# A change to a kernel

A Trainium2 kernel in Tile. Each change is traced through the code before it is run; then its result is given, and at the end why.

## The inputs

From the reference program:

~~~python
D_MODEL = 2048
BATCH = 1
SEQ = 256
DEPTH = 1
N_MEM = 256
MIX_W = D_MODEL // 2
GLA_HEADS = 4
GLA_DV = MIX_W // GLA_HEADS
GLA_DK = GLA_DV // 2
GLA_RANK = 16
GLA_TAU = 16.0
GLA_CHUNK = 64
SB_HEADS = 8
SB_DH = MIX_W // SB_HEADS
SB_BLOCK = 128
MEM_HEADS = 4
MEM_DH = MIX_W // MEM_HEADS
N_BRANCH = 3
D_FF = int(math.ceil(8 * D_MODEL / 3 / 256) * 256)
EPS = 1e-6
SPLIT_SIZES = [
    GLA_HEADS * GLA_DK,
    GLA_HEADS * GLA_DK,
    GLA_HEADS * GLA_DV,
    GLA_HEADS * GLA_DV,
    GLA_RANK,
    SB_HEADS * SB_DH,
    SB_HEADS * SB_DH,
    SB_HEADS * SB_DH,
    MEM_HEADS * MEM_DH,
    N_BRANCH * D_MODEL,
]
IN_W = int(sum(SPLIT_SIZES))
SPLIT_POINTS = [int(p) for p in np.cumsum(SPLIT_SIZES)[:-1]]
kernel_name = "hybrid_gla_stickbreaking_memxattn_gated"
_drawn_inputs = setup_inputs
def setup_inputs(seed: int = 0) -> dict:
    key = jax.random.key(seed)
    ks = jax.random.split(key, 24)
    L, D = DEPTH, D_MODEL
    def w(k, shape, fan_in):
        return jax.random.normal(k, shape, jnp.float32) * (fan_in ** -0.5)
    def gain(k, shape):
        return 1.0 + 0.02 * jax.random.normal(k, shape, jnp.float32)
    return {
        "x": jax.random.normal(ks[0], (BATCH, SEQ, D), jnp.float32),
        "mem": jax.random.normal(ks[1], (BATCH, N_MEM, D), jnp.float32),
        "attn_norm": gain(ks[2], (L, D)),
        "w_in": w(ks[3], (L, D, IN_W), D),
        "gla_w_a2": w(ks[4], (L, GLA_RANK, GLA_HEADS * GLA_DK), GLA_RANK),
        "gla_b_a": 0.1 * jax.random.normal(ks[5], (L, GLA_HEADS * GLA_DK), jnp.float32),
        "gla_out_norm": gain(ks[6], (L, GLA_DV)),
        "w_br_gla": w(ks[7], (L, GLA_HEADS * GLA_DV, D), GLA_HEADS * GLA_DV),
        "sb_q_norm": gain(ks[8], (L, SB_DH)),
        "sb_k_norm": gain(ks[9], (L, SB_DH)),
        "w_br_sb": w(ks[10], (L, SB_HEADS * SB_DH, D), SB_HEADS * SB_DH),
        "mem_norm": gain(ks[11], (L, D)),
        "w_mem_kv": w(ks[12], (L, D, 2 * MEM_HEADS * MEM_DH), D),
        "mem_q_norm": gain(ks[13], (L, MEM_DH)),
        "mem_k_norm": gain(ks[14], (L, MEM_DH)),
        "w_br_mem": w(ks[15], (L, MEM_HEADS * MEM_DH, D), MEM_HEADS * MEM_DH),
        "w_o": w(ks[16], (L, D, D), D),
        "ffn_norm": gain(ks[17], (L, D)),
        "w_gate_up": w(ks[18], (L, D, 2 * D_FF), D),
        "w_down": w(ks[19], (L, D_FF, D), D_FF),
    }
def setup_inputs(seed=0):
    import zlib
    import numpy as np
    out = dict(_drawn_inputs(seed))
    spreads = {}
    factors = {'attn_norm': 3.408,
     'gla_b_a': 4.056,
     'gla_out_norm': 8.0,
     'sb_q_norm': 29.378,
     'sb_k_norm': 25.3,
     'mem_norm': 8.0,
     'mem_q_norm': 8.0,
     'mem_k_norm': 8.0,
     'ffn_norm': 12.112}
    for name, (base, spread) in spreads.items():
        noise = np.random.default_rng([zlib.crc32(name.encode()), seed]).standard_normal(out[name].shape)
        drawn = base * np.exp(spread * noise) if base else spread * noise
        out[name] = __import__('jax').numpy.asarray(drawn.astype(out[name].dtype))
    for name, factor in factors.items():
        out[name] = (out[name] * factor).astype(out[name].dtype)
    return out
~~~

## The kernel

This version passes the check below. Parts that the changes do not touch are left out, as marked.

~~~python
from contextlib import ExitStack
import numpy as np
import concourse.bass as bass
import concourse.tile as tile
from concourse import mybir
from concourse._compat import with_exitstack
F32 = mybir.dt.float32
F32R = mybir.dt.float32r
I32 = mybir.dt.int32
AF = mybir.ActivationFunctionType
ALU = mybir.AluOpType
AX = mybir.AxisListType
P = 128
T = 256
D = 2048
KD = D // P
NB = 512
KG = 4
MIX = 1024
GH, GDK, GDV, GR, GC = 4, 128, 256, 16, 64
SH, SD = 8, 128
MH, MD = 4, 256
FF = 5632
EPS = 1e-6
TAU = 16.0
SP = KG
PAD = 96
A_GA = 3072
O_GQ, O_GK, O_GV, O_GR, O_SQ = 0, 512, 1024, 2048, 3072
O_SK, O_SV, O_MQ, O_G = O_SQ + MIX, O_SQ + 2 * MIX, O_SQ + 3 * MIX, O_SQ + 4 * MIX
VECS = {
# ... lines 32 to 40 left out
C_ID, C_STRICT, C_CAUSAL = 0, P, 2 * P
C_R = 3 * P
R_LATER, R_ONES, R_TRI, R_REST, R_IND = (P * i for i in range(5))
R_W = R_IND + 2
C_W = C_R + R_W
# ... lines 46 to 58 left out
    scale = [1, 1, 1, 1, 1, 1 / TAU, 1 / TAU, 1 / TAU]
    return np.concatenate([b.astype(np.float32) * np.float32(s) for b, s in zip(blocks, scale)], 1)
@with_exitstack
def trunk(ctx: ExitStack, tc: tile.TileContext, a, out):
    nc = tc.nc
    PS = bass.MemoryType.PSUM
    dve, act, pe = nc.vector, nc.scalar, nc.tensor
    const = ctx.enter_context(tc.tile_pool(name="const", bufs=1))
    IT = 2 * NB
    dram = ctx.enter_context(tc.tile_pool(name="dram", bufs=1, space=bass.MemoryType.DRAM))
    free_raw, splits, turn = [], [], [0]
    def widen(name, raw, w, side="right"):
        pool = tc.alloc_tile_pool(name=name, bufs=1, side=side, reuse_waits="tile")
        free_raw.extend([(pool, raw)] * raw)
        splits.extend([(pool, w)] * w)
        return pool
    def narrow(pool):
        for x in (free_raw, splits):
            x[:] = [y for y in x if y[0] is not pool]
        pool.release()
    pad = tc.alloc_tile_pool(name="pad", bufs=1, side="right")
    pad.tile([P, PAD], F32, name="pad")
    ring1 = widen("ring1", 3, 4)
    gog = tc.alloc_tile_pool(name="gog", bufs=2, side="right")
    small = ctx.enter_context(tc.tile_pool(name="small", bufs=2))
    main = ctx.enter_context(tc.tile_pool(name="main", bufs=1))
    xpool = ctx.enter_context(tc.tile_pool(name="xpool", bufs=1))
    fpool = ctx.enter_context(tc.tile_pool(name="fpool", bufs=1))
    ps = ctx.enter_context(tc.tile_pool(name="ps", bufs=4, space=PS))
    def acc():
        return ps.tile([P, NB], F32, tag="acc", name="acc", bufs=4)
    def tmp():
        return ps.tile([P, NB], F32, tag="tmp", name="tmp", bufs=4)
    background, making = [], set()
    def step():
        while background:
            try:
                return next(background[0])
            except StopIteration:
                background.pop(0)
    def flush():
        while background:
            step()
    def pipelined(stages, n, gap, pause=False):
        for r in range(n + gap * (len(stages) - 1)):
            for i in reversed(range(len(stages))):
                j = r - gap * i
                if 0 <= j < n:
                    stages[i](j)
                    yield
            if pause:
                yield
    def split(hi, lo, src, scale=None):
        if scale is None:
            act.copy(hi, src)
            dve.tensor_tensor(lo, src, hi.bitcast(F32), op=ALU.subtract)
        else:
            act.activation(hi, src, AF.Copy, scale=scale)
            dve.scalar_tensor_tensor(lo, src, scale, hi.bitcast(F32), op0=ALU.mult, op1=ALU.subtract)
    def rsqrt_mean(ss, n, width):
        m = small.tile([P, width], F32, name="rs_m", bufs=4)
        dve.tensor_scalar(m[:], ss, 1.0 / n, EPS, op0=ALU.mult, op1=ALU.add)
        h = small.tile([P, width], I32, name="rs_h", bufs=4)
        dve.tensor_scalar(h[:], m[:].bitcast(I32), 1, None, op0=ALU.logical_shift_right)
        yi = small.tile([P, width], I32, name="rs_i", bufs=4)
        dve.tensor_scalar(yi[:], h[:], float(0x5F3759DF), -1.0, op0=ALU.subtract, op1=ALU.mult)
        y = yi[:].bitcast(F32)
        for k in range(4):
            t = small.tile([P, width], F32, name="rs_t", bufs=4)
            dve.scalar_tensor_tensor(t[:], y, -0.5, y, op0=ALU.mult, op1=ALU.mult)
            dve.tensor_tensor(t[:], t[:], m[:], op=ALU.mult)
            yn = small.tile([P, width], F32, name=f"rs_y{k}", bufs=4)
            dve.scalar_tensor_tensor(yn[:], t[:], 1.5, y, op0=ALU.add, op1=ALU.mult)
            y = yn[:]
        return y
    def loads():
        slot = pool, bufs = free_raw.pop(0)
        return pool.tile([P, KG, NB], F32, tag="raw", name="raw", bufs=bufs), lambda: free_raw.append(slot)
    def parts():
        turn[0] += 1
        pool, n = splits[turn[0] % len(splits)]
        return [pool.tile([P, IT], F32R, tag=f"w{x}", name=f"w{x}", bufs=n) for x in "hl"]
    kit, halves = None, []
    def piece():
        if kit is not None:
            return kit.tile([P, NB], F32, tag="cv", name="cv", bufs=8)
        if not halves:
            two = gog.tile([P, 2, NB], F32, name="two", tag="g_og")
            halves.extend([two[:, 1], two[:, 0]])
        return halves.pop()
    def gemm(xs, w, c0, row0=0, first=(), load=nc.sync.dma_start):
        o = [acc() for _ in range(2)]
        nk = len(xs)
        sizes = list(first)
        sizes += [min(KG, nk - k) for k in range(sum(sizes), nk, KG)]
        k0 = 0
        for n in sizes:
            xp = [x() if callable(x) else x for x in xs[k0 : k0 + n]]
            raw, done = loads()
            r0 = row0 + k0
            load(raw[:, :n], w[c0 // NB, :, r0 : r0 + n])
            for g in range(0, n, 2):
                m = min(2, n - g)
                wh, wl = (x[:].rearrange("p (k n) -> p k n", k=2) for x in parts())
                split(wh[:, :m], wl[:, :m], raw[:, g : g + m])
                if g + m == n:
                    done()
                for t in range(2):
                    s = slice(t * P, (t + 1) * P)
                    for j in range(m):
                        xh, xl = xp[g + j]
                        k = k0 + g + j
                        pe.matmul(o[t][:], xh[:, s], wh[:, j], start=k == 0, stop=False)
                        pe.matmul(o[t][:], xh[:, s], wl[:, j], start=False, stop=False)
                        pe.matmul(o[t][:], xl[:, s], wh[:, j], start=False, stop=k == nk - 1)
                step()
            k0 += n
        return o
    def sgemm(xs, forms, w, blks, p, row0=0, late=False, moved=True):
        nk = len(xs)
        o = {(t, j): acc() for t in range(2) for j in range(2)}
        x0, x1 = tmp(), tmp()
        c, q, loaded, begun = {}, {}, {}, set()
        def load(j, k):
            raw, done = loads()
            n = min(KG, nk - k)
            nc.sync.dma_start(raw[:, :n], w[blks[j], :, row0 + k : row0 + k + n])
            return raw, done
        def mm(dst, xp, wh, wl, last):
            xh, xl = xp
            pe.matmul(dst[:], xh, wh, start=id(dst) not in begun, stop=False, skip_group_check=True)
            begun.add(id(dst))
            pe.matmul(dst[:], xh, wl, start=False, stop=False, skip_group_check=True)
            pe.matmul(dst[:], xl, wh, start=False, stop=last, skip_group_check=True)
        def half(raw, g):
            wh, wl = (x[:].rearrange("p (k n) -> p k n", k=2) for x in parts())
            split(wh, wl, raw[:, g : g + 2])
            return wh, wl
        def prod(dst, left, b, last, *sums):
            for g in range(0, p, 2):
                for to, of in sums:
                    x, y = (q[i][0][:, g : g + 2] for i in (to, of))
                    dve.tensor_tensor(x, x, y, op=ALU.add)
                wh, wl = half(q[b][0], g)
                for i in range(2):
                    mm(dst, left[g + i], wh[:, i], wl[:, i], last and g + i == p - 1)
                step()
        def single(h, t):
            return [[x[:, t * P : (t + 1) * P] for x in xs[h * SP + i]] for i in range(SP)]
        def formed(f):
            return [[x[:, f, i] for x in forms] for i in range(SP)]
        def made():
            while id(forms) in making:
                step()
        def put(at, *src):
            if late or at[0]:
                c[at] = piece()
                dst = c[at][:]
            else:
                dst = o[at][:]
                begun.add(id(o[at]))
            if len(src) == 1:
                act.copy(dst, src[0][:])
            else:
                dve.tensor_tensor(dst, src[0][:], src[1][:], op=ALU.subtract)
        def fetch(i, j, k):
            q[i] = load(j, k)
            loaded.update({(j, k + g): (q[i][0], g, None) for g in range(p, SP, 2)})
        def p1():
            fetch(21, 0, SP)
            prod(x0, single(1, 0), 21, False)
            put((0, 0), x0)
        def p2(last):
            fetch(11, 0, 0)
            prod(o[0, 0], single(0, 0), 11, last)
            if moved and not late:
                nc.gpsimd.dma_start(q[11][0][:, :p], q[21][0][:, :p], accum_op=ALU.add)
        def p3(last):
            if 12 not in q:
                fetch(12, 1, 0)
            prod(o[0, 1], formed(0), 12, last)
        def q4(last):
            prod(o[1, 0], single(0, 1), 11, last, *([] if moved and not late else [(11, 21)]))
        def p5():
            fetch(22, 1, SP)
            prod(x1, formed(1), 21, True, (21, 22))
            c["p5"] = piece()
            act.copy(c["p5"][:], x1[:])
        def p6():
            if 12 not in q:
                fetch(12, 1, 0)
            nc.gpsimd.dma_start(q[22][0][:, :p], q[12][0][:, :p], accum_op=ALU.add)
            prod(x0, formed(2), 21, False, (21, 12))
            put((0, 1), c["p5"], x0)
        def p7():
            prod(x0, formed(3), 22, True)
            put((1, 0), x0)
            put((1, 1), c["p5"], x0)
# ... lines 257 to 282 left out
        for n, (what, *args) in enumerate(seq):
# ... lines 284 to 289 left out
            for j in range(2):
                if j not in gone and (p7,) not in seq[n + 1 :] and not {(0, j), (1, j)} & left:
                    gone.append(j)
                    def result(t, j=j):
                        if (t, j) in c:
                            dve.tensor_tensor(c[t, j][:], o[t, j][:], c[t, j][:], op=ALU.add)
                            return c[t, j][:]
                        return o[t, j][:]
                    yield j, result
    def form_tiles():
        return [fpool.tile([P, 4, SP, P], F32R, name=f"s{x}", tag=f"s{x}") for x in "hl"]
    def make_forms(parts, place):
        def add(dst, a, b, op=ALU.add):
            dve.tensor_tensor(dst, a, b, op=op)
        def make():
            a = {}
            for k in range(2):
                for i in range(2):
                    at = piece()
                    a[i, k] = at[:].rearrange("p (k t) -> p k t", k=SP)
                    n = 0
                    for h, l in parts:
                        m = h.shape[1]
                        lo, hi = max(k * SP, n), min((k + 1) * SP, n + m)
                        if lo < hi:
                            add(
                                a[i, k][:, lo - k * SP : hi - k * SP],
                                *(x[:, lo - n : hi - n, i * P : (i + 1) * P].bitcast(F32) for x in (h, l)),
                            )
                        n += m
                    yield
            a11, a12, a21, a22 = a[0, 0], a[0, 1], a[1, 0], a[1, 1]
            for f, dst, x, y, op in (
                (1, a21, a22, a21, ALU.subtract),
                (3, a22, a12, a22, ALU.subtract),
                (2, a12, a21, a12, ALU.subtract),
                (0, a11, a11, a12, ALU.add),
            ):
                add(dst, x, y, op)
                yield
                split(place[0][:, f], place[1][:, f], dst)
                yield
            making.remove(id(place))
        making.add(id(place))
        background.append(make())
        return place
    def transpose(dst, src):
        pe.transpose(dst, src, ident)
    def load_T(tiles, src, gain, stage):
# ... lines 339 to 341 left out
        def chunk(k):
            if k not in have:
                g, G = (k, 1) if k < 2 else (k // 2 * 2, 2)
                have.update(range(g, g + G))
                r = stage.tile([P, 2, T], F32, name="xraw", tag="xraw", bufs=6)
# ... lines 347 to 355 left out
    def token_rstd(name, src, r, n):
        ss = const.tile([P, 2], F32, name=f"{name}_ss")
        for t in range(2):
            raw, done = loads()
            x = raw[:].rearrange("p g n -> p (g n)")
            nc.sync.dma_start(x, src[t * P : (t + 1) * P, :])
            act.activation(x, x, AF.Square, accum_out=ss[:, t : t + 1])
            done()
            yield
        y = rsqrt_mean(ss[:], D, 2)
        dve.tensor_copy(r[:], y)
        dve.tensor_scalar(n[:], y, -1.0, None, op0=ALU.mult)
    def evac(dst, o, rstd):
        for t in range(2):
            act.activation(dst[:, t], o[t][:], AF.Copy, scale=rstd[:, t : t + 1])
    def project(dst, xs, w, c0, rstd):
        for n in range(0, MIX, NB):
            evac(dst[:, :, n : n + NB], gemm(xs, w, c0 + n), rstd)
    def normed_T(dst, src, heads, dim, gain, scratch):
        ss = small.tile([P, 2, heads], F32, name="hn_ss")
# ... lines 376 to 405 left out
    w_in, w_kv = a["w_in"], a["w_mem_kv"]
    vecs = const.tile([P, sum(VECS.values())], F32, name="vecs")
    def first():
        nc.scalar.dma_start(vecs[:], a["vecs"])
        act.preload_act_table_set("natural_log_exp_and_others")
# ... lines 411 to 417 left out
    opool = tc.alloc_tile_pool(name="mems", bufs=2, side="right", reuse_waits="tile")
    sec = tc.alloc_tile_pool(name="sec", bufs=1)
    def section(name, tag):
        return sec.tile([P, 2, MIX], F32, tag=tag, name=name)
    def pair(name):
        t = main.tile([P, 2, 2, MIX], F32, tag="resid", name=name)
        return t[:, 0], t[:, 1]
    def chunks(t):
        return t.rearrange("p a b -> p (a b)").rearrange("p (c t) -> p c t", c=8)
# ... lines 427 to 429 left out
    mempool = tc.alloc_tile_pool(name="mempool", bufs=2)
    zeros = mempool.tile([P, NB], mybir.dt.bfloat16, name="zeros", bufs=1)
    dve.memset(zeros[:], 0.0)
    idle = tmp()
    for _ in range(8):
        pe.matmul(idle[:], zeros[:, :P], zeros[:], start=True, stop=True)
    def outT():
        return [opool.tile([P, 8, T], F32R, tag="o", name=f"o{x}", bufs=4) for x in "hl"]
    mems = load_T([outT(), outT()], a["memT"], g_mem, mempool)
    cst = const.tile([P, C_R], F32, name="cst")
    cr = const.tile([P, R_W], F32R, name="cr")
    r_mem, nr_mem, r_x, nr_x = (const.tile([P, 2], F32, name=n) for n in ("r_mem", "nr_mem", "r_x", "nr_x"))
    def load_consts():
        raw, done = loads()
        r = raw[:].rearrange("p g n -> p (g n)")
        nc.sync.dma_start(r[:, :C_W], a["consts"])
        act.copy(cst[:], r[:, :C_R])
        act.copy(cr[:], r[:, C_R:C_W])
        done()
        yield
# ... lines 450 to 453 left out
    xtiles = [xpool.tile([P, KD, T], F32R, name=f"xT{x}", tag=f"xT{x}") for x in "hl"]
    xs = load_T([xtiles], a["xT"], g_attn, mempool)
    ind = cr[:, R_IND : R_IND + 2]
    later, ones, tri, rest = (cr[:, i : i + P] for i in (R_LATER, R_ONES, R_TRI, R_REST))
    g_sqs = const.tile([P, 1], F32, name="g_sqs")
    dve.tensor_scalar(g_sqs[:], gain["sb_q_norm"], SD**-0.5, None, op0=ALU.mult)
    background += [token_rstd("mem", a["mem"], r_mem, nr_mem), load_consts()]
    o1 = gemm(mems, w_kv, NB)
    flush()
    evac(mk[:, :, :NB], o, r_mem)
    evac(mk[:, :, NB:], o1, r_mem)
    def load_x():
        for k in range(0, KD, 2):
            xs[k]()
            yield
    background.append(normed_T(mkT, mk, MH, MD, g_mk, lambda: mempool.tile([P, NB], F32, name="hn_sq", tag="hn")))
    background.append(load_x())
    background.append(token_rstd("x", a["x"], r_x, nr_x))
    project(mv, mems, w_kv, MIX, r_mem)
    flush()
    xs = [x() for x in xs]
    mempool.release()
    att = tc.alloc_tile_pool(name="att", bufs=2)
    pre = widen("pre", 1, 0, "left")
    opool.release()
    def ring(tag, bufs, dtype=F32):
        return att.tile([P, NB], dtype, tag=tag, name=tag, bufs=bufs)
    def ra():
        return ring("ra", 4)
    def rb():
        return ring("rb", 2)
    def rc():
        return ring("rc", 2, F32R)
    def rd():
        return ring("rd", 2, F32R)
    def outside(name):
        return dram.tile([P, 8, T], F32, name=name)
    def put_out(o, c, src):
        for i in range(src.shape[1] // T):
            v = att.tile([P, T], F32, name="out", tag="out", bufs=2)
            act.copy(v[:], src[:, i * T : (i + 1) * T])
            nc.scalar.dma_start(o[:, c + i], v[:])
    def fetch_out(o):
        high, low = outT()
        def work():
            raw, done = loads()
            v = raw[:].rearrange("p g n -> p (g n)").rearrange("p (c t) -> p c t", c=8)
            nc.sync.dma_start(v, o[:])
            yield
            for c in range(0, 8, 4):
                split(high[:, c : c + 4], low[:, c : c + 4], v[:, c : c + 4])
                if c == 4:
                    done()
                yield
        background.append(work())
        return high, low
    od_mem, od_sb = outside("od_mem"), outside("od_sb")
    m_pr, m_prT = {}, {}
    def m_scores(h):
# ... lines 513 to 518 left out
        mx = small.tile([P, 2], F32, name="mx")
        dve.tensor_reduce(mx[:], sv, axis=AX.X, op=ALU.max)
        dve.tensor_scalar(mx[:], mx[:], -(MD**-0.5), None, op0=ALU.mult)
        m_pr[h] = pr = ra()[:].rearrange("p (a b) -> p a b", a=2)
        sm = small.tile([P, 2], F32, name="sm")
        for t in range(2):
            act.activation(
                pr[:, t], sv[:, t], AF.Exp, bias=mx[:, t : t + 1], scale=MD**-0.5, accum_out=sm[:, t : t + 1]
            )
        dve.reciprocal(sm[:], sm[:])
        for t in range(2):
            dve.tensor_scalar(pr[:, t], pr[:, t], sm[:, t : t + 1], None, op0=ALU.mult)
    def m_turn(h):
        pr = m_pr.pop(h)
        pt = tmp()
        for m in range(2):
            for t in range(2):
                transpose(pt[:, m * T + t * P : m * T + (t + 1) * P], pr[:, t, m * P : (m + 1) * P])
        m_prT[h] = prT = rb()[:].rearrange("p (a b) -> p a b", a=2)
        act.copy(prT.rearrange("p m t -> p (m t)"), pt[:])
    def m_out(h):
# ... lines 540 to 550 left out
        put_out(od_mem, 2 * h, o[:])
    def wide(dst, c0, p=SP):
        for j, result in sgemm(xs, sx, w_in, (c0 // NB, c0 // NB + 1), p):
            for t in range(2):
                v = dst[:, t, j * NB : (j + 1) * NB]
                act.activation(v, result(t), AF.Copy, scale=r_x[:, t : t + 1])
    sx = make_forms([xtiles], form_tiles())
# ... lines 558 to 567 left out
    skT_sv = main.tile([P, 2, 2, MIX], F32, tag="resid", name="skT_sv")
# ... lines 569 to 575 left out
    wide(sv_, O_SV)
    def sigmoid(dst, o, t, table):
        if table:
            act.activation(dst, o, AF.Sigmoid, scale=r_x[:, t : t + 1])
        else:
            act.activation(dst, o, AF.Exp, scale=nr_x[:, t : t + 1])
            dve.tensor_scalar(dst, dst, 3e38, None, op0=ALU.min)
            act.activation(dst, dst, AF.Ln, bias=1.0)
            act.activation(dst, dst, AF.Exp, scale=-1.0)
    W = 3 * P
    def diagonal(x):
        return x[:, :W].rearrange("p (b q) -> p b q", b=3)[:, 0:3:2, :]
    strict2 = strict.unsqueeze(1).to_broadcast([P, 2, P])
    s_l, s_n = {}, {}
    def s_scores(h):
# ... lines 591 to 597 left out
        nl = rb()
        dve.scalar_tensor_tensor(nl[:, :W], z[:, :W], 0.0, ls[:, :W], op0=ALU.max, op1=ALU.add)
        dve.scalar_tensor_tensor(ls[:, :W], z[:, :W], 0.0, ls[:, :W], op0=ALU.min, op1=ALU.subtract)
        dve.tensor_tensor(diagonal(nl), diagonal(nl), strict2, op=ALU.mult)
        s_n[h] = nh, nlo = rc(), rd()
        split(nh[:, :W], nlo[:, :W], nl[:, :W])
    def s_rest(h):
        ls = s_l[h]
        r = tmp()
        for i, n in enumerate(s_n.pop(h)):
            pe.matmul(r[:, :W], later, n[:, :W], start=i == 0, stop=False)
            pe.matmul(r[:, P:T], ones, n[:, T:W], start=False, stop=i == 1)
        dve.tensor_tensor(ls[:, :W], ls[:, :W], r[:, :W], op=ALU.subtract)
        act.activation(ls[:, :W], ls[:, :W], AF.Exp)
        dve.tensor_tensor(diagonal(ls), diagonal(ls), strict2, op=ALU.mult)
    def s_out(h):
        ls = s_l.pop(h)
        o = tmp()
        pe.matmul(o[:, 0:T], sv_[:, 0, h * SD : (h + 1) * SD], ls[:, 0:T], start=True, stop=False)
        pe.matmul(o[:, P:T], sv_[:, 1, h * SD : (h + 1) * SD], ls[:, T:W], start=False, stop=True)
        put_out(od_sb, h, o[:, :T])
    flush()
    background.append(pipelined((s_scores, s_rest, s_out), SH, 1, True))
    gqk, gv = section("gqk", "a"), section("gv", "d")
    wide(gqk, O_GQ, 2)
    wide(gv, O_GV, 2)
    flush()
    sqT = None
    gr = section("gr", "b")
    for j, result in sgemm(xs, sx, w_in, (O_GR // NB, O_GR // NB + 1), SP):
        for t in range(2):
            sg, o = ra()[:], result(t)
            sigmoid(sg, o, t, False)
            v = gr[:, t, j * NB : (j + 1) * NB]
            act.activation(v, o, AF.Copy, scale=r_x[:, t : t + 1])
            dve.tensor_tensor(v, v, sg, op=ALU.mult)
    narrow(ring_a)
    opool = tc.alloc_tile_pool(name="opool", bufs=4, side="right", reuse_waits="tile")
    narrow(pre)
    gl = tc.alloc_tile_pool(name="gl", bufs=1, reuse_waits="tile")
    def gate():
        return piece()[:] if kit is not None else gl.tile([P, NB], F32, tag="sg", name="sg", bufs=2)[:]
    S = [gl.tile([P, GDV], F32, name=f"S{h}", bufs=1) for h in range(GH)]
    o_gla, g_og = [], []
    causal4 = causal.bitcast(I32).unsqueeze(1).to_broadcast([P, GH, P])
    def gla():
        for t in range(2):
            ls, e = ra(), rb()
# ... lines 646 to 648 left out
            u = tmp()
            pe.matmul(u[:], gaT[:, t * P : (t + 1) * P], e[:GR], start=True, stop=True)
            dve.scalar_tensor_tensor(ls[:], u[:], r_x[:, t : t + 1], ls[:], op0=ALU.mult, op1=ALU.add)
            e = rb()
            act.activation(e[:], ls[:], AF.Abs)
            act.activation(e[:], e[:], AF.Exp, scale=-1.0)
            act.activation(e[:], e[:], AF.Ln, bias=1.0)
            dve.scalar_tensor_tensor(ls[:], ls[:], 0.0, e[:], op0=ALU.min, op1=ALU.subtract)
            lh, ll = rc(), rd()
            split(lh[:], ll[:], ls[:])
            yield
            yield
            yield
            b, bl, dc = tmp(), tmp(), tmp()
            for dst, w in ((b, tri), (bl, rest)):
                pe.matmul(dst[:], w, lh[:], start=True, stop=False)
                pe.matmul(dst[:], w, ll[:], start=False, stop=True)
            for h in range(GH):
                for i, l in enumerate((lh, ll)):
# ... lines 668 to 671 left out
            act.activation(qe[:], b[:], AF.Exp)
            act.activation(ke[:], b[:], AF.Exp, scale=-1.0)
            act.activation(kd[:], bl[:], AF.Exp)
            dec = small.tile([P, 2 * GH], F32, name="g_dec")
            act.activation(dec[:], dc[:, : 2 * GH], AF.Exp)
            dve.scalar_tensor_tensor(qe[:], gqk[:, t, :512], GDK**-0.5, qe[:], op0=ALU.mult, op1=ALU.mult)
            dve.tensor_tensor(ke[:], gqk[:, t, 512:], ke[:], op=ALU.mult)
            dve.tensor_tensor(kd[:], gqk[:, t, 512:], kd[:], op=ALU.mult)
            yield
            yield
            turned = []
            for src in (qe, ke):
                p = tmp()
                for h in range(GH):
                    transpose(p[:, h * P : (h + 1) * P], src[:, h * GDK : (h + 1) * GDK])
                turned.append(rb()[:].rearrange("p (h t) -> p h t", h=GH))
                dve.tensor_copy(turned[-1].rearrange("p h t -> p (h t)"), p[:])
                yield
            qeT, keT = turned
            yield
            p = tmp()
            for h in range(GH):
                pe.matmul(p[:, h * P : (h + 1) * P], keT[:, h], qeT[:, h], start=True, stop=True)
            sT = ra()[:].rearrange("p (h t) -> p h t", h=GH)
            nc.gpsimd.memset(sT, 0.0)
            dve.copy_predicated(sT, causal4, p[:].rearrange("p (h t) -> p h t", h=GH))
            yield
            yield
            og = gog.tile([P, GH, GDV], F32, name="g_og", tag="g_og")
            ss = small.tile([P, GH], F32, name="g_ss")
            o = [tmp(), tmp()]
            ov = [o[h // 2][:, h % 2 * GDV : (h % 2 + 1) * GDV] for h in range(GH)]
            vh = [gv[:, t, h * GDV : (h + 1) * GDV] for h in range(GH)]
            for c in range(2):
                s = slice(c * GC, (c + 1) * GC)
                for h in range(GH):
                    if c == 0:
                        pe.matmul(ov[h], sT[:, h], vh[h], start=h % 2 == 0, stop=False, skip_group_check=True)
                    if (t, c) != (0, 0):
                        pe.matmul(ov[h][s], qeT[:, h, s], S[h][:], start=False, stop=c == 1, skip_group_check=True)
                if (t, c) != (1, 1):
                    d = [tmp(), tmp()]
                    for h in range(GH):
                        dh = d[h // 2][:, h % 2 * GDV : (h % 2 + 1) * GDV]
                        pe.matmul(dh, kd[s, h * GDK : (h + 1) * GDK], vh[h][s], start=True, stop=True)
                        if (t, c) == (0, 0):
                            dve.tensor_copy(S[h][:], dh)
                        else:
                            f = dec[:, 2 * h + c : 2 * h + c + 1]
                            dve.scalar_tensor_tensor(S[h][:], S[h][:], f, dh, op0=ALU.mult, op1=ALU.add)
                    yield
                    yield
            for h in range(GH):
                act.activation(og[:, h], ov[h], AF.Square, accum_out=ss[:, h : h + 1])
                dve.tensor_copy(og[:, h], ov[h])
            y = rsqrt_mean(ss[:], GDV, GH)
            yield
            dve.tensor_tensor(og[:], og[:], y.unsqueeze(2).to_broadcast([P, GH, GDV]), op=ALU.mult)
            yield
            ogf = og[:].rearrange("p h d -> p (h d)")
            dve.tensor_tensor(ogf, ogf, gr[:, t], op=ALU.mult)
            yield
            g_og.append(ogf)
    def gla_T():
        o_gla.extend(outT())
        for t, ogf in enumerate(g_og):
            for c in range(0, 8, 4):
                for e_ in range(2):
                    p = tmp()
                    for q in range(2):
                        ch = c + e_ + 2 * q
                        transpose(p[:, q * P : (q + 1) * P], ogf[:, ch * P : (ch + 1) * P])
                    split(
                        *(x[:, c + e_ : c + e_ + 3 : 2, t * P : (t + 1) * P] for x in o_gla),
                        p[:, :T].rearrange("p (c t) -> p c t", c=2),
                        g_gla[:, e_ : e_ + 1],
                    )
                    yield
    steps = gla()
    next(steps)
    raw, done = loads()
    raw = raw[:].rearrange("p g n -> p (g n)").rearrange("p (k n) -> p k n", k=KD)
    nc.sync.dma_start(raw, a["w_ga"])
    p = tmp()
    for k0 in range(0, KD, 8):
        hi, lo = (x[:].rearrange("p (k n) -> p k n", k=8) for x in parts())
        split(hi, lo, raw[:, k0 : k0 + 8])
        if k0 == 8:
            done()
        for j in range(8):
            xh, xl = xs[k0 + j]
            pe.matmul(p[:, :T], hi[:, j], xh, start=k0 + j == 0, stop=False)
            pe.matmul(p[:, :T], hi[:, j], xl, start=False, stop=False)
            pe.matmul(p[:, :T], lo[:, j], xh, start=False, stop=k0 + j == KD - 1)
    gaT = gl.tile([GR, T], F32, name="gaT", bufs=1)
    dve.tensor_copy(gaT[:], p[:GR, :T])
    o_mem = fetch_out(od_mem)
    background.append(steps)
    def to_chunks(src, n, hi, lo, gain):
        yield
        for c in range(0, 4, 2):
            p = tmp()
            for q in range(2):
                for t in range(2):
                    i = n + (c + q) * P
                    transpose(p[:, q * T + t * P : q * T + (t + 1) * P], src[t][:, i : i + P])
            if gain is None:
                split(*(x[:, c : c + 2].rearrange("p c t -> p (c t)") for x in (hi, lo)), p[:])
            else:
                for q in range(2):
                    i = n // P + c + q
                    split(hi[:, c + q], lo[:, c + q], p[:, q * T : (q + 1) * T], gain[:, i : i + 1])
            yield
    merged = main.tile([P, 2, D], F32, name="merged", tag="resid")
    def merge(g, y, n, first):
        for t in range(2):
            m = merged[:, t, n : n + NB]
            if first:
                dve.tensor_tensor(m, y[t][:], g[t], op=ALU.mult)
            else:
                dve.tensor_tensor(g[t], y[t][:], g[t], op=ALU.mult)
                dve.tensor_tensor(m, m, g[t], op=ALU.add)
    def pairs(t):
        return [(t[0][:, k], t[1][:, k]) for k in range(8)]
    xo = pairs(o_mem)
    for n in range(0, D, NB):
        g = gemm(xs, w_in, O_G + n)
        if n + NB == D:
            flush()
            gl.release()
            att.release()
            sec.release()
            ring2 = widen("ring2", 3, 1, "left")
            kit = mrg = tc.alloc_tile_pool(name="mrg", bufs=1, reuse_waits="tile")
            o_sb = fetch_out(od_sb)
        sg = [gate() for _ in range(2)]
        for t in range(2):
            sigmoid(sg[t], g[t][:], t, False)
        merge(sg, gemm(xo, a["w_br_mem"], n), n, True)
    background.append(gla_T())
    tm, later_on = [], []
    for b, w_br in ((1, "w_br_sb"), (0, "w_br_gla")):
        if b == 0:
            flush()
        xo = pairs((o_gla, o_sb)[b])
        for n0 in range(0, D, 2 * NB):
            gs = []
            k = (b * D + n0) // NB
            for _, result in sgemm(xs, sx, a["w_gate"], (k, k + 1), 4):
                gs.append([piece()[:] for t in range(2)])
                for t in range(2):
                    act.activation(gs[-1][t], result(t), AF.Sigmoid, scale=r_x[:, t : t + 1])
            if b == 0 and n0 > 0:
                sm_ = make_forms(tm[:1], form_tiles())
            for n, g in zip((n0, n0 + NB), gs):
                merge(g, gemm(xo, a[w_br], n), n, False)
                if b == 0:
                    if n == n0:
                        tm.append(outT())
                    part = [x[:, n // NB % 2 * 4 : n // NB % 2 * 4 + 4] for x in tm[-1]]
                    (background if len(tm) == 1 else later_on).append(
                        to_chunks([merged[:, t] for t in range(2)], n, *part, None)
                    )
    background[:0] = later_on
    ms = pairs(tm[0]) + pairs(tm[1])
    hh = xpool.tile([P, KD, T], F32R, name="hh", tag="xTh")
    hl = xpool.tile([P, KD, T], F32R, name="hl", tag="xTl")
    x2 = None
    x2d = dram.tile([P, 2, D], F32, name="x2d")
    ss = small.tile([P, 2, 4], F32, name="x2_ss", bufs=1)
    for n0 in range(0, D, 2 * NB):
        xr = []
        for n in (n0, n0 + NB):
            xr.append(gog.tile([P, 2, NB], F32, name="xr", tag="g_og"))
            nc.sync.dma_start(xr[-1][:], a["x"][:, n : n + NB].rearrange("(t p) n -> p t n", p=P))
        for j, result in sgemm(ms, sm_, a["w_o"], (n0 // NB, n0 // NB + 1), 2, late=n0 == 0):
            if x2 is None:
                x2 = main.tile([P, 2, D], F32, name="x2", tag="resid")
            n = n0 + j * NB
            for t in range(2):
                v = x2[:, t, n : n + NB]
                dve.tensor_tensor(v, result(t), xr[j][:, t], op=ALU.add)
                act.activation(xr[j][:, t], v, AF.Square, accum_out=ss[:, t, n // NB : n // NB + 1])
                nc.gpsimd.dma_start(x2d[:, t, n : n + NB], v)
            k = n // P
            background.append(
                to_chunks([x2[:, t] for t in range(2)], n, hh[:, k : k + 4], hl[:, k : k + 4], g_ffn)
            )
    hs = [(hh[:, k], hl[:, k]) for k in range(KD)]
    s2 = small.tile([P, 2], F32, name="s2")
    dve.tensor_reduce(s2[:], ss[:], axis=AX.X, op=ALU.add)
    r2 = const.tile([P, 2], F32, name="r2")
    dve.tensor_copy(r2[:], rsqrt_mean(s2[:], D, 2))
    mrg.release()
    opool.release()
    gog.release()
    ring3 = widen("ring3", 0, 1)
    kit = ffn = tc.alloc_tile_pool(name="ffn", bufs=1, reuse_waits="tile")
    sf = make_forms([(hh, hl)], form_tiles())
    NF = FF // NB
    for part in (range(0, 4), range(4, 8), range(8, NF)):
        fs, tiles = [], []
        for i in part:
# ... lines 875 to 883 left out
            f = [kit.tile([P, 4, T], F32R, name=f"f{x}", bufs=4) for x in "hl"]
# ... lines 885 to 887 left out
            if len(tiles) == 2:
                sd = main.tile([P, 2, 4, SP, P], F32R, name="sd", tag="resid")
                sd = make_forms(tiles, [sd[:, 0], sd[:, 1]])
        final = part[-1] == NF - 1
        if final:
            x2s = [fpool.tile([P, D], F32, tag=f"s{x}", name="x2s") for x in "hl"]
            for t in range(2):
                nc.gpsimd.dma_start(x2s[t][:], x2d[:, t])
        def stored(n, result, width=NB):
            for t in range(2):
                for c in range(0, NB, width):
                    v = x2s[t][:, n + c : n + c + width]
                    dve.tensor_tensor(v, v, result(t)[:, c : c + width], op=ALU.add)
                    nc.sync.dma_start(out[t * P : (t + 1) * P, n + c : n + c + width], v)
        for n0 in range(0, D, 2 * NB):
            if final and n0 > 0:
                for n in (n0, n0 + NB):
                    o = gemm(fs, a["w_down"], n, row0=4 * part[0])
                    stored(n, lambda t: o[t], NB // 2 if n + NB == D else NB)
                continue
            blks = (n0 // NB, n0 // NB + 1)
            for j, result in sgemm(fs, sd, a["w_down"], blks, 4, row0=4 * part[0], moved=False):
                n = n0 + j * NB
                if final:
                    stored(n, result)
                    continue
                for t in range(2):
                    v = piece()
                    act.copy(v[:], result(t))
                    nc.gpsimd.dma_start(x2d[:, t, n : n + NB], v[:], accum_op=ALU.add)
    for pool in (ffn, ring3, ring2, ring1, pad):
        pool.release()
def kernel(**inputs):
    import concourse.bacc as bacc
    from concourse.bass_utils import run_bass_kernel_spmd
    def cols(v):
        return np.ascontiguousarray(v.reshape(-1, P).T)
    v = {k: np.asarray(x)[0] for k, x in inputs.items()}
    arrays = {
        "x": v["x"],
        "xT": np.ascontiguousarray(v["x"].T),
        "mem": v["mem"],
        "memT": np.ascontiguousarray(v["mem"].T),
        "gla_b_a": np.ascontiguousarray(np.broadcast_to(v["gla_b_a"], (P, v["gla_b_a"].size))),
        "consts": constants(),
    }
    def tiled(w):
        k, n = w.shape
        return np.ascontiguousarray(w.reshape(k // P, P, n // NB, NB).transpose(2, 1, 0, 3))
    w = v["w_in"]
    arrays["w_ga"] = np.ascontiguousarray(w[:, A_GA : A_GA + P].reshape(KD, P, P).transpose(1, 0, 2))
    w = np.concatenate([w[:, :A_GA], w[:, A_GA + GR :]], 1)
    arrays["w_in"] = tiled(np.concatenate([w[:, :O_G], w[:, O_G + 2 * D :]], 1))
    arrays["w_gate"] = tiled(w[:, O_G : O_G + 2 * D])
    arrays["gla_w_a2"] = v["gla_w_a2"]
    arrays["vecs"] = np.concatenate([cols(v[n]) for n in VECS], 1)
    for n in ("w_mem_kv", "w_br_gla", "w_br_sb", "w_br_mem"):
        arrays[n] = tiled(v[n])
    arrays["w_o"] = tiled(v["w_o"])
    arrays["w_gate_up"] = tiled(v["w_gate_up"])
    arrays["w_down"] = tiled(v["w_down"])
    nc = bacc.Bacc("TRN2", target_bir_lowering=False, num_devices=1, dynamic_dma_scratch_size=2048)
    a = {
        n: nc.dram_tensor(f"in_{n}", x.shape, mybir.dt.from_np(x.dtype), kind="ExternalInput").ap()
        for n, x in arrays.items()
    }
    out = nc.dram_tensor("out", (T, D), F32, kind="ExternalOutput").ap()
    with tile.TileContext(nc) as tc:
        trunk(tc, a, out)
    r = run_bass_kernel_spmd(nc, [{f"in_{n}": x for n, x in arrays.items()}], core_ids=[0])
    return r.results[0]["out"][None]
~~~

## The check

Each version is built for the chip and then run in the instruction-level simulator with its race detector on. The run must end, and the outputs must be finite and agree with the reference within bounds. A version can fail by a data race, a semaphore race, a deadlock, NaN or inf, wrong values, a read of memory that it has not written, or a refusal by the build. The simulator fills memory that was never written with NaN and refuses most reads of bytes that still belong to an earlier tile. Tile gives a tile its slot at its first write; tiles of one tag take their slots in the order in which the code first writes them, while other ready work may be reordered; a deadlock over slots is found when the kernel is built.

## Change 1, to the kernel above

~~~diff
--- before.py
+++ after.py
@@ -146,7 +146,7 @@
             two = gog.tile([P, 2, NB], F32, name="two", tag="g_og")
             halves.extend([two[:, 1], two[:, 0]])
         return halves.pop()
-    def gemm(xs, w, c0, row0=0, first=(), load=nc.sync.dma_start):
+    def gemm(xs, w, c0, row0=0, first=(), load=nc.sync.dma_start, fine=False):
         o = [acc() for _ in range(2)]
         nk = len(xs)
         sizes = list(first)
@@ -171,6 +171,8 @@
                         pe.matmul(o[t][:], xh[:, s], wh[:, j], start=k == 0, stop=False)
                         pe.matmul(o[t][:], xh[:, s], wl[:, j], start=False, stop=False)
                         pe.matmul(o[t][:], xl[:, s], wh[:, j], start=False, stop=k == nk - 1)
+                    if fine and t == 0:
+                        step()
                 step()
             k0 += n
         return o
@@ -493,8 +495,8 @@
             v = att.tile([P, T], F32, name="out", tag="out", bufs=2)
             act.copy(v[:], src[:, i * T : (i + 1) * T])
             nc.scalar.dma_start(o[:, c + i], v[:])
-    def fetch_out(o):
-        high, low = outT()
+    def fetch_out(o, place):
+        high, low = place
         def work():
             raw, done = loads()
             v = raw[:].rearrange("p g n -> p (g n)").rearrange("p (c t) -> p c t", c=8)
@@ -635,8 +637,9 @@
     opool = tc.alloc_tile_pool(name="opool", bufs=4, side="right", reuse_waits="tile")
     narrow(pre)
     gl = tc.alloc_tile_pool(name="gl", bufs=1, reuse_waits="tile")
-    def gate():
-        return piece()[:] if kit is not None else gl.tile([P, NB], F32, tag="sg", name="sg", bufs=2)[:]
+    def pause(n):
+        for _ in range(n):
+            yield
     S = [gl.tile([P, GDV], F32, name=f"S{h}", bufs=1) for h in range(GH)]
     o_gla, g_og = [], []
     causal4 = causal.bitcast(I32).unsqueeze(1).to_broadcast([P, GH, P])
@@ -656,9 +659,7 @@
             dve.scalar_tensor_tensor(ls[:], ls[:], 0.0, e[:], op0=ALU.min, op1=ALU.subtract)
             lh, ll = rc(), rd()
             split(lh[:], ll[:], ls[:])
-            yield
-            yield
-            yield
+            yield from pause(4)
             b, bl, dc = tmp(), tmp(), tmp()
             for dst, w in ((b, tri), (bl, rest)):
                 pe.matmul(dst[:], w, lh[:], start=True, stop=False)
@@ -677,8 +678,7 @@
             dve.scalar_tensor_tensor(qe[:], gqk[:, t, :512], GDK**-0.5, qe[:], op0=ALU.mult, op1=ALU.mult)
             dve.tensor_tensor(ke[:], gqk[:, t, 512:], ke[:], op=ALU.mult)
             dve.tensor_tensor(kd[:], gqk[:, t, 512:], kd[:], op=ALU.mult)
-            yield
-            yield
+            yield from pause(3)
             turned = []
             for src in (qe, ke):
                 p = tmp()
@@ -686,17 +686,16 @@
                     transpose(p[:, h * P : (h + 1) * P], src[:, h * GDK : (h + 1) * GDK])
                 turned.append(rb()[:].rearrange("p (h t) -> p h t", h=GH))
                 dve.tensor_copy(turned[-1].rearrange("p h t -> p (h t)"), p[:])
-                yield
+                yield from pause(2)
             qeT, keT = turned
-            yield
+            yield from pause(2)
             p = tmp()
             for h in range(GH):
                 pe.matmul(p[:, h * P : (h + 1) * P], keT[:, h], qeT[:, h], start=True, stop=True)
             sT = ra()[:].rearrange("p (h t) -> p h t", h=GH)
             nc.gpsimd.memset(sT, 0.0)
             dve.copy_predicated(sT, causal4, p[:].rearrange("p (h t) -> p h t", h=GH))
-            yield
-            yield
+            yield from pause(3)
             og = gog.tile([P, GH, GDV], F32, name="g_og", tag="g_og")
             ss = small.tile([P, GH], F32, name="g_ss")
             o = [tmp(), tmp()]
@@ -719,8 +718,7 @@
                         else:
                             f = dec[:, 2 * h + c : 2 * h + c + 1]
                             dve.scalar_tensor_tensor(S[h][:], S[h][:], f, dh, op0=ALU.mult, op1=ALU.add)
-                    yield
-                    yield
+                    yield from pause(3)
             for h in range(GH):
                 act.activation(og[:, h], ov[h], AF.Square, accum_out=ss[:, h : h + 1])
                 dve.tensor_copy(og[:, h], ov[h])
@@ -749,6 +747,8 @@
                     yield
     steps = gla()
     next(steps)
+    at_sb, at_mem = outT(), outT()
+    o_mem = fetch_out(od_mem, at_mem)
     raw, done = loads()
     raw = raw[:].rearrange("p g n -> p (g n)").rearrange("p (k n) -> p k n", k=KD)
     nc.sync.dma_start(raw, a["w_ga"])
@@ -763,9 +763,10 @@
             pe.matmul(p[:, :T], hi[:, j], xh, start=k0 + j == 0, stop=False)
             pe.matmul(p[:, :T], hi[:, j], xl, start=False, stop=False)
             pe.matmul(p[:, :T], lo[:, j], xh, start=False, stop=k0 + j == KD - 1)
+        step()
     gaT = gl.tile([GR, T], F32, name="gaT", bufs=1)
     dve.tensor_copy(gaT[:], p[:GR, :T])
-    o_mem = fetch_out(od_mem)
+    flush()
     background.append(steps)
     def to_chunks(src, n, hi, lo, gain):
         yield
@@ -782,20 +783,20 @@
                     i = n // P + c + q
                     split(hi[:, c + q], lo[:, c + q], p[:, q * T : (q + 1) * T], gain[:, i : i + 1])
             yield
-    merged = main.tile([P, 2, D], F32, name="merged", tag="resid")
-    def merge(g, y, n, first):
-        for t in range(2):
-            m = merged[:, t, n : n + NB]
-            if first:
-                dve.tensor_tensor(m, y[t][:], g[t], op=ALU.mult)
-            else:
-                dve.tensor_tensor(g[t], y[t][:], g[t], op=ALU.mult)
-                dve.tensor_tensor(m, m, g[t], op=ALU.add)
     def pairs(t):
         return [(t[0][:, k], t[1][:, k]) for k in range(8)]
-    xo = pairs(o_mem)
+    merged = main.tile([P, 2, D], F32, name="merged", tag="resid")
+    ysd = dram.tile([P, 2, D], F32, name="ysd")
     for n in range(0, D, NB):
-        g = gemm(xs, w_in, O_G + n)
+        o = gemm(pairs(o_mem), a["w_br_mem"], n, fine=True)
+        for t in range(2):
+            act.copy(merged[:, t, n : n + NB], o[t][:])
+        if n == NB:
+            rest_of = background[:]
+            background.clear()
+            o_sb = fetch_out(od_sb, at_sb)
+            background.extend(rest_of)
+    for n in range(0, D, NB):
         if n + NB == D:
             flush()
             gl.release()
@@ -803,35 +804,52 @@
             sec.release()
             ring2 = widen("ring2", 3, 1, "left")
             kit = mrg = tc.alloc_tile_pool(name="mrg", bufs=1, reuse_waits="tile")
-            o_sb = fetch_out(od_sb)
-        sg = [gate() for _ in range(2)]
-        for t in range(2):
-            sigmoid(sg[t], g[t][:], t, False)
-        merge(sg, gemm(xo, a["w_br_mem"], n), n, True)
+        o = gemm(pairs(o_sb), a["w_br_sb"], n, fine=True)
+        for t in range(2):
+            y = gl.tile([P, NB], F32, name="y", tag="y", bufs=2) if kit is None else piece()
+            act.copy(y[:], o[t][:])
+            nc.gpsimd.dma_start(ysd[:, t, n : n + NB], y[:])
     background.append(gla_T())
     tm, later_on = [], []
-    for b, w_br in ((1, "w_br_sb"), (0, "w_br_gla")):
+    for b in (2, 1, 0):
         if b == 0:
             flush()
-        xo = pairs((o_gla, o_sb)[b])
+            xo = pairs(o_gla)
         for n0 in range(0, D, 2 * NB):
+            yr = []
+            if b == 1:
+                for n in (n0, n0 + NB):
+                    yr.append(gog.tile([P, 2, NB], F32, name="yr", tag="g_og"))
+                    nc.sync.dma_start(yr[-1][:], ysd[:, :, n : n + NB])
             gs = []
             k = (b * D + n0) // NB
-            for _, result in sgemm(xs, sx, a["w_gate"], (k, k + 1), 4):
+            for j, result in sgemm(xs, sx, a["w_gate"], (k, k + 1), 4):
                 gs.append([piece()[:] for t in range(2)])
                 for t in range(2):
-                    act.activation(gs[-1][t], result(t), AF.Sigmoid, scale=r_x[:, t : t + 1])
-            if b == 0 and n0 > 0:
+                    g = gs[-1][t]
+                    act.activation(g, result(t), AF.Sigmoid, scale=r_x[:, t : t + 1])
+                    m = merged[:, t, n0 + j * NB : n0 + (j + 1) * NB]
+                    if b == 2:
+                        dve.tensor_tensor(m, m, g, op=ALU.mult)
+                    elif b == 1:
+                        dve.tensor_tensor(g, yr[j][:, t], g, op=ALU.mult)
+                        dve.tensor_tensor(m, m, g, op=ALU.add)
+            if b:
+                continue
+            if n0 > 0:
                 sm_ = make_forms(tm[:1], form_tiles())
             for n, g in zip((n0, n0 + NB), gs):
-                merge(g, gemm(xo, a[w_br], n), n, False)
-                if b == 0:
-                    if n == n0:
-                        tm.append(outT())
-                    part = [x[:, n // NB % 2 * 4 : n // NB % 2 * 4 + 4] for x in tm[-1]]
-                    (background if len(tm) == 1 else later_on).append(
-                        to_chunks([merged[:, t] for t in range(2)], n, *part, None)
-                    )
+                y = gemm(xo, a["w_br_gla"], n)
+                for t in range(2):
+                    m = merged[:, t, n : n + NB]
+                    dve.tensor_tensor(g[t], y[t][:], g[t], op=ALU.mult)
+                    dve.tensor_tensor(m, m, g[t], op=ALU.add)
+                if n == n0:
+                    tm.append(outT())
+                part = [x[:, n // NB % 2 * 4 : n // NB % 2 * 4 + 4] for x in tm[-1]]
+                (background if len(tm) == 1 else later_on).append(
+                    to_chunks([merged[:, t] for t in range(2)], n, *part, None)
+                )
     background[:0] = later_on
     ms = pairs(tm[0]) + pairs(tm[1])
     hh = xpool.tile([P, KD, T], F32R, name="hh", tag="xTh")
@@ -937,8 +955,8 @@
     w = v["w_in"]
     arrays["w_ga"] = np.ascontiguousarray(w[:, A_GA : A_GA + P].reshape(KD, P, P).transpose(1, 0, 2))
     w = np.concatenate([w[:, :A_GA], w[:, A_GA + GR :]], 1)
-    arrays["w_in"] = tiled(np.concatenate([w[:, :O_G], w[:, O_G + 2 * D :]], 1))
-    arrays["w_gate"] = tiled(w[:, O_G : O_G + 2 * D])
+    arrays["w_in"] = tiled(w[:, :O_G])
+    arrays["w_gate"] = tiled(w[:, O_G:])
     arrays["gla_w_a2"] = v["gla_w_a2"]
     arrays["vecs"] = np.concatenate([cols(v[n]) for n in VECS], 1)
     for n in ("w_mem_kv", "w_br_gla", "w_br_sb", "w_br_mem"):
~~~

### Trace

1. The hunks in order.
   - `gemm` gains `fine`, which adds a `step()` after the t=0 matmuls.
   - `fetch_out` takes its two tiles from the caller.
   - `gate` is removed and `pause(n)` added. The pauses in `gla` lengthen.
   - `at_sb, at_mem = outT(), outT()` (tag `o`, 4 slots) and the od_mem fetch move ahead of the `w_ga` product, with a `step()` per k0 and a `flush()`.
   - The mem branch is computed into `merged` ungated. The sb branch goes to the new DRAM tile `ysd` through `y` (gl tag `y`, 2 slots, or `piece()`).
   - The gate loop covers b = 2, 1, 0 and uses `yr` in gog tag `g_og` (2 slots).
   - Host: `w_in` ends at O_G and `w_gate` is everything after it.

2. Host layout. After the 16 rank columns are removed, w has 13328 - 16 = 13312 columns. O_G = 3072 + 4096 = 7168, which leaves 6144 = 3*2048 for `w_gate`, 12 blocks of 512. `k = (b * D + n0) // NB` gives 8 and 10 at b=2, 4 and 6 at b=1, 0 and 2 at b=0, each with k+1, so the highest is 11. The mem gate formerly sat at O_G + 2D, which is block 8. The removed `gemm(xs, w_in, O_G + n)` was the printed reader of `w_in` past O_G. The indices agree.

3. Is the algebra kept? The mem loop copies `o[t]` into `merged[:, t, n:n+NB]` for n = 0, 512, 1024, 1536. At b=2, `m = m * g` uses columns `n0 + j*NB`. At b=1, `g = yr[j][:, t] * g` and `m += g`. At b=0, `g = y*g` and `m += g`. That is the sum of three gated branches. Sigmoid with scale r_x equals the old Exp/Ln chain. Each `m` is written by the mem loop before b=2 multiplies it.

4. Slots of tag `o`. `at_sb` is requested first but written second. The first writes run mem (2), sb (2), gla (2), tm[0] (2), tm[1] (2). With 4 slots, gla takes mem's pair, whose last readers are the mem gemms, issued before `gla_T`. tm[0] takes sb's pair after the sb gemms, and tm[1] takes gla's pair: its `to_chunks` sit in `later_on` until after the last gla gemm. Had slots gone by request order, gla would wait on sb's gemms, also earlier. No cycle in either case.

5. Does the early fetch find its data and a raw slot? od_mem is filled by `m_out`, whose stores were issued before the earlier flushes (body partly left out). After `narrow(pre)`, ring1 supplies 3 raws. `w_ga` holds one; the step at k0=0 runs `work()`, which takes a second and loads od_mem. At k0=8 `done()` comes first, then the step splits c=0..3; `flush()` splits c=4..7 and frees the raw. `steps` is not yet in `background`, so no part of `gla` reads `gaT` before `dve.tensor_copy(gaT[:], ...)`.

6. The swap at n == NB. `background` holds `[steps]` or nothing. It is copied and cleared, the sb work is appended, and the rest is extended, giving `[work_sb, steps]`. A mem gemm has nk=8: 2 loads * 2 pairs * 2 steps = 8 steps. `work_sb` needs about 4, so it finishes during n=1024. In a fine step gemm holds one raw and work another, 2 of 3. `gemm(pairs(o_sb), ...)` at n=0 therefore reads split tiles. od_sb was filled by `s_out` and flushed before `gr`.

7. Does the fine step break an accumulation group? `o[0]` and `o[1]` are `acc` tiles, and the `gla` work in between writes only `tmp` tiles. The Trainium skill's PSUM page says first_mm clears bits over one bank by written quadrants; each tile here fills a whole bank, so a start in a tmp bank leaves acc alone. `wh`/`wl` stay live across the step, but neither `gla` nor `fetch_out` calls `parts()`.

8. tmp budget. `gla` needs 3 (`b, bl, dc`) and later 4 (`o`, `d`), while `sgemm` holds `x0, x1`. Can they overlap now that `gla` has more pauses? At n = 1536 of the sb loop `flush()` drains `gla` before any gate sgemm. Only `gla_T` runs beside sgemm, with 1 tmp at a time, so 3 of 4.

9. Tag `y` and the release. For n = 0, 512, 1024, two [P,512] fp32 tiles come from gl at 2 KiB each, the size the old `sg` had with 2 slots, so gl does not grow. At n = 1536 gl is released after the flush, `kit` becomes mrg, and `y` comes from `cv` (8 slots). Outstanding gpsimd DMA reads of gl's `y` are accessors that the pool release waits for. `act.copy` reads PSUM and the DMA reads SBUF, both legal.

10. `ysd` is written on the gpsimd queue by 8 DMAs covering t=0,1 and four n. It is read on sync as `ysd[:, :, n : n + NB]`, shape [P,2,512], matching `yr`. The Trainium skill's DMA page says queue placement does not order such a pair; the completion semaphore does. `ysd` is a tile in a DRAM pool, so its accesses are tracked and the wait is generated. No byte is read unwritten.

11. `yr` against `g_og`: could it deadlock? Both slots hold the two `og` tiles until `gla_T` transposes them. `gla_T` has 8 yields, and is appended before b=2. One `prod` with p=4 steps twice, seven products over the first K group give 14 steps, so `gla_T` has ended inside the first b=2 sgemm, before the first `yr` write at b=1. At b=1, n0=1024, the new `yr` pair waits for the DVE products of n0=0, all issued earlier. Even if later raw loads queued on sync behind that wait, those products need only raws already loaded. The later `xr` tiles follow the last `yr` reads. It closes.

12. `cv` pressure. At b=2 and b=1 the four gs pieces die in the j loop, earlier than with the old merge after a gemm. At b=0, n0=1024, gs (4) plus four form pieces reach 8 of 8, an order this change keeps. The two `y` pieces are freed by their DMAs, which depend on no later work.

13. Names. `gate` and `merge` have no remaining printed caller; the FFN lines left out (875 to 883, 885 to 887) could only be assumed not to call them. `pause` is a parameter inside `pipelined`, so the new function does not disturb it. `xo` is set at b == 0 before use. The gpsimd memset of `sT` may queue behind a `y` DMA that waits for a gemm, and the sb gemm does not need `gla`.

14. Precision. The mem gate moves from plain gemm to sgemm with split operands, the form already used for the other gates, and feeds a sigmoid. A small growth in error is expected.

15. Weighing: no fault was found. The riskiest new access is the `yr` read of `ysd` into slots last held by `og`. It is closed by tracking of the DRAM tile and by `background.append(gla_T())` ahead of two full sgemms. The remaining doubt is the omitted lines and the accuracy of the mem gate. The forecast is a pass.

Verdict before the run: it passes the check (chance of passing: 88 in 100).

### Result

The version passed the check. It also gave the right result on a Trainium2 chip.

## Why change 1 passed

A near version read memory that it had not written, or went out of bounds:

~~~text
RuntimeError: Attempt to read data for sbuf tensor oh_3748 (id: 660) accessed memory that's potentially conflicting with
  - wh_3589 (line 140, id: 636)
~~~

From that version to this one:

~~~diff
--- before.py
+++ after.py
@@ -496,6 +496,6 @@
             act.copy(v[:], src[:, i * T : (i + 1) * T])
             nc.scalar.dma_start(o[:, c + i], v[:])
-    def fetch_out(o):
-        high, low = outT()
+    def fetch_out(o, place):
+        high, low = place
         def work():
             raw, done = loads()
@@ -748,4 +748,6 @@
     steps = gla()
     next(steps)
+    at_sb, at_mem = outT(), outT()
+    o_mem = fetch_out(od_mem, at_mem)
     raw, done = loads()
     raw = raw[:].rearrange("p g n -> p (g n)").rearrange("p (k n) -> p k n", k=KD)
@@ -762,7 +764,8 @@
             pe.matmul(p[:, :T], hi[:, j], xl, start=False, stop=False)
             pe.matmul(p[:, :T], lo[:, j], xh, start=False, stop=k0 + j == KD - 1)
+        step()
     gaT = gl.tile([GR, T], F32, name="gaT", bufs=1)
     dve.tensor_copy(gaT[:], p[:GR, :T])
-    o_mem, o_sb = fetch_out(od_mem), None
+    flush()
     background.append(steps)
     def to_chunks(src, n, hi, lo, gain):
@@ -792,5 +795,5 @@
             rest_of = background[:]
             background.clear()
-            o_sb = fetch_out(od_sb)
+            o_sb = fetch_out(od_sb, at_sb)
             background.extend(rest_of)
     for n in range(0, D, NB):
~~~

The place that could most easily break is the first mem product. `gemm(pairs(o_mem), a["w_br_mem"], n, fine=True)` now comes before every other `gemm` or `sgemm` whose steps could have run that fetch. In `gemm` the t=0 matmuls of the first pair are written before the first `step()`, and they read `xh, xl` of chunks 0 and 1. `fetch_out` writes those chunks only in its second step. The code decides: reads and writes are ordered as the code issues them, so the splits must come first.

In this version the two `step()` calls of the `w_ga` loop issue the load and the split of chunks 0 to 3. `flush()` issues chunks 4 to 7 before `background.append(steps)`.

The near version called `fetch_out(od_mem)` after that loop, with no `flush()`. Its first mem matmuls read an `oh` tile that nothing had written. The message says that bytes read as `oh_3748` conflict with `wh_3589`, a tile from `parts()`. That `oh_3748` is the mem high tile, lying where a narrowed ring pool held its `wh`, is likely; the allocation of `ring_a` is left out. Before the change `gemm(xs, w_in, O_G + n)` came first and its steps ran the fetch.

The trace in hindsight. The forecast was right. Step 5 decided it: it counts the fetch through both `step()` calls and `flush()`. It does not say that the very next product reads those tiles before its own first step, and step 15 ranks the `ysd` read as riskiest, whereas the near version failed on an `oh` tile. Step 8 is wrong to say that only `gla_T` runs beside `sgemm`: at b=0 the `to_chunks` generator appended after the gemm at n=512 is still in the background when the `sgemm` of n0=1024 steps. It also holds one `tmp` tile at a time, so the count of 3 of 4 stands. Step 11 rests partly on left-out lines: the sequence of `sgemm` products is not printed, so 14 steps in the first group is a guess. Step 13 assumes that the left-out FFN lines do not call `gate` or `merge`. The pass settles the doubt about `gate` and `merge`, the `g_og` order, and the accuracy doubt of step 14 for these inputs; it does not confirm the figure of 14 steps.

To carry over. When a change moves a product ahead of others whose `step()` calls ran a background generator, check that every chunk the product reads from that generator has its write issued, as by a step or `flush()`, before the matmul that reads it.
